# A change to a kernel

A Trainium2 kernel in Tile. Each change is traced through the code before it is run; then its result is given, and at the end why.

## The inputs

From the reference program:

~~~python
D_MODEL = 1024
BATCH = 1
SEQ = 512
DEPTH = 2
MEM_LEN = 256
EPS = 1e-6
NEG_INF = -1e30
FORCE_SCORE = 1e4
CONV_CH = 512
CONV_WIDTH = 31
NSA_HEADS = 8
NSA_KV_GROUPS = 2
NSA_HEAD_DIM = 64
CMP_BLOCK = 32
CMP_STRIDE = 16
CMP_HIDDEN = 256
SLC_BLOCK = 64
N_SELECT = 16
WINDOW = 512
NSA_QBLOCK = 64
MLA_HEADS = 4
Q_RANK = 384
KV_RANK = 256
QK_NOPE = 128
QK_ROPE = 64
V_DIM = 128
ROPE_THETA = 10000.0
ATTN_QBLOCK = 128
REL_BUCKETS = 32
REL_MAX_DIST = 128
XATTN_HEADS = 4
XATTN_HEAD_DIM = 128
FFN_HIDDEN = -(-8 * D_MODEL // (3 * 256)) * 256
IN_SIZES = (2 * CONV_CH, NSA_HEADS * NSA_HEAD_DIM, 6 * NSA_KV_GROUPS * NSA_HEAD_DIM, 3 * NSA_HEADS, Q_RANK, KV_RANK, QK_ROPE, 3 * D_MODEL)
IN_COLS = 2 * CONV_CH + NSA_HEADS * NSA_HEAD_DIM + 6 * NSA_KV_GROUPS * NSA_HEAD_DIM + 3 * NSA_HEADS + Q_RANK + KV_RANK + QK_ROPE + 3 * D_MODEL
kernel_name = 'hybrid_conformer_nsa_mla_block'
~~~

The reference program's inputs, by name, type and shape:

~~~text
x: float32 [1, 512, 1024]
mem: float32 [1, 256, 1024]
positions: int32 [1, 512]
rel_bias: float32 [32, 8]
norm_mix: float32 [2, 1024]
norm_xattn: float32 [2, 1024]
norm_mem: float32 [2, 1024]
norm_ffn: float32 [2, 1024]
norm_final: float32 [1024]
w_in: float32 [2, 1024, 6104]
conv_w: float32 [2, 31, 512]
conv_b: float32 [2, 512]
conv_ln_g: float32 [2, 512]
conv_ln_b: float32 [2, 512]
w_branch_conv: float32 [2, 512, 1024]
cmp_pos_k: float32 [2, 32, 64]
cmp_w1_k: float32 [2, 2048, 256]
cmp_b1_k: float32 [2, 256]
cmp_w2_k: float32 [2, 256, 64]
cmp_pos_v: float32 [2, 32, 64]
cmp_w1_v: float32 [2, 2048, 256]
cmp_b1_v: float32 [2, 256]
cmp_w2_v: float32 [2, 256, 64]
w_branch_nsa: float32 [2, 512, 1024]
mla_norm_q: float32 [2, 384]
mla_norm_kv: float32 [2, 256]
w_uq: float32 [2, 384, 768]
w_ukv: float32 [2, 256, 1024]
w_branch_mla: float32 [2, 512, 1024]
w_out: float32 [2, 1024, 1024]
w_xq: float32 [2, 1024, 512]
w_xkv: float32 [2, 1024, 1024]
w_xo: float32 [2, 512, 1024]
w_gate_up: float32 [2, 1024, 5632]
w_down: float32 [2, 2816, 1024]
~~~

## The kernel

This version passes the check below. Parts that the changes do not touch are left out, as marked.

~~~python
import math
from contextlib import ExitStack, nullcontext
from functools import partial
from itertools import chain, cycle, islice, product as pairs
import concourse.bass as bass
import concourse.tile as tile
from concourse import mybir
from concourse._compat import with_exitstack
F32 = mybir.dt.float32
F32R = mybir.dt.float32r
I32 = mybir.dt.int32
AF = mybir.ActivationFunctionType
OP = mybir.AluOpType
PSUM = bass.MemoryType.PSUM
DRAM = bass.MemoryType.DRAM
L = 2
T = 512
D = 1024
NT = T // 128
KD = D // 128
MEM = 256
EPS = 1e-6
NEG = -1e30
CH = 512
TAPS = 31
HEADS = 8
NCMP = 31
FFN = 2816
NBIAS = 640
Z_A, Z_B, Z_Q = 0, 512, 1024
Z_KC, Z_VC, Z_KS, Z_VS, Z_KW, Z_VW = 1536, 1664, 1792, 1920, 2048, 2176
Z_G, Z_CQ, Z_CKV, Z_KR = 2304, 2328, 2712, 2968
Z_M = 3032
def pieces(value, bits, n):
    out = []
    for _ in range(n - 1):
        e = math.frexp(value)[1]
        step = 2.0 ** (e - bits)
        part = math.floor(value / step) * step
        out.append(part)
        value -= part
    return out + [value]
@with_exitstack
def kernel_body(ctx, tc, x, mem, positions, rel_bias, norm_mix, norm_xattn, norm_mem, norm_ffn, norm_final,
# ... lines 45 to 50 left out
    low = ctx.enter_context(tc.tile_pool(name="low", bufs=1))
    cst = ctx.enter_context(tc.tile_pool(name="cst", bufs=1))
    sb = ctx.enter_context(tc.tile_pool(name="sb", bufs=1))
    odd = ctx.enter_context(tc.tile_pool(name="odd", bufs=1))
    ps = ctx.enter_context(tc.tile_pool(name="ps", bufs=1, space=PSUM))
    dr = ctx.enter_context(tc.tile_pool(name="dr", bufs=1, space=DRAM))
    BUFS = {"op": 36, "P": 6, "PTh": 2, "PTl": 2, "raw": 2, "wh": 3, "wl": 3, "o8": 1, "u": 2, "ca": 4, "BT": 2,
            "st": 16, "st2": 8, "gB": 1, "vec": 1, "kc": 1, "vc": 1, "g24": 1, "rst": 1, "vT": 1, "gm": 2}
    PBUFS = {"mm": 3, "pv": 1, "s": 2, "t": 2}
    ODD = {"u", "st2", "vT", "g24", "rst"}
    def new(tag, shape=(128, 512), dt=F32, name=None):
        return (odd if tag in ODD else sb).tile(list(shape), dt, name=name or tag, tag=tag, bufs=BUFS[tag])
    def bank(tag, name=None):
        return ps.tile([128, 512], F32, name=name or f"ps_{tag}", tag=tag, bufs=PBUFS[tag])
    def f(ap):
        return ap.bitcast(F32)
    end = object()
    def mm3(o, lh, ll, rh, rl, start, stop):
        nc.tensor.matmul(o, lh, rh, start=start, stop=False)
        nc.tensor.matmul(o, lh, rl, start=False, stop=False)
        tick(nc.tensor.matmul(o, ll, rh, start=False, stop=stop))
    def hilo(hi, lo, src, scale=None):
        if scale is None:
            nc.scalar.copy(hi, src)
            nc.vector.tensor_tensor(lo, src, f(hi), op=OP.subtract)
        else:
            nc.scalar.activation(hi, src, AF.Copy, scale=scale)
            nc.vector.scalar_tensor_tensor(lo, src, scale, f(hi), op0=OP.mult, op1=OP.subtract)
    def load(parts):
        raw = new("raw", (128, 2048))
        for view, src in parts(raw):
            nc.sync.dma_start(view, src)
        return raw
    def unit(src, shape):
        n = math.prod(shape)
        h = new("wh", (128, 1024), F32R)
        l = new("wl", (128, 1024), F32R)
        names = " ".join("abc"[:len(shape)])
        kw = dict(zip("abc", shape))
        hv = h[:, :n].rearrange(f"p ({names}) -> p {names}", **kw) if len(shape) > 1 else h[:, :n]
        lv = l[:, :n].rearrange(f"p ({names}) -> p {names}", **kw) if len(shape) > 1 else l[:, :n]
        hilo(hv, lv, src)
        return hv, lv
    def fm_blocks(w, cols, kt):
        per = 2048 // (kt * 128)
        for i in range(0, len(cols), per):
            c = cols[i:i + per]
            n = len(c)
            def parts(raw):
                rv = raw[:, :kt * n * 128].rearrange("p (k c) -> p k c", k=kt)
                j = 0
                while j < n:
                    e = j + 1
                    while e < n and c[e] == c[e - 1] + 128:
                        e += 1
                    yield (rv[:, :, j * 128:e * 128],
                           w[:, c[j]:c[j] + (e - j) * 128].rearrange("(k p) c -> p k c", p=128))
                    j = e
            raw = load(parts)
            rv = raw[:, :kt * n * 128].rearrange("p (k c) -> p k c", k=kt)
            for j in range(n):
                yield unit(rv[:, :, j * 128:(j + 1) * 128], (kt, 128))
    def fm_steps(o, wu, xs, kt, cols=((0, 512),)):
        wh, wl = wu
        for c0, c1 in cols:
            for k in range(kt):
                yield
                xh, xl = xs(k)
                mm3(o[:, c0:c1], wh[:, k, :], wl[:, k, :], xh[:, c0:c1], xl[:, c0:c1], k == 0, k == kt - 1)
    def run(steps):
        for _ in steps:
            pass
    def fm_gemm(*args):
        run(fm_steps(*args))
    mhalf = low.tile([128, 8], F32, name="mhalf")
    nc.vector.memset(mhalf, -0.5)
    warm = low.tile([128, 8], F32, name="warm")
    seen = low.tile([128, 1], F32, name="seen")
# ... lines 129 to 131 left out
    pos_i = low.tile([128, NT], I32, name="pos_i")
    pos_f = low.tile([128, NT], F32, name="pos_f")
    freq = low.tile([128, 56], F32, name="freq")
    ident = cst.tile([128, 128], F32, name="ident")
    ones = cst.tile([128, 128], F32, name="ones")
# ... lines 137 to 140 left out
    xd = dr.tile([T, D], F32, name="xd")
    vd = dr.tile([HEADS, NBIAS], F32, name="vd")
    md = dr.tile([4, 128, 2 * MEM], F32, name="md")
    hTh = cst.tile([128, KD, T], F32R, name="hTh")
    hTl = cst.tile([128, KD, T], F32R, name="hTl")
    def hx(k):
        return hTh[:, k, :], hTl[:, k, :]
    def rows_bcast(src, n):
        return bass.AP(tensor=src.tensor, offset=src.offset, ap=[[0, 128], [1, n]])
    def load_gain(vec):
        g = new("gB", (128, D))
        nc.scalar.dma_start(g, rows_bcast(vec, D))
        return g
    def rstd_of(ss, n):
        r = new("st", (128, 8), name="rs")
        if n == 2:
            nc.vector.scalar_tensor_tensor(r[:, 0:1], ss[:, 0:1], EPS, ss[:, 1:2], op0=OP.add, op1=OP.add)
        else:
            nc.vector.tensor_scalar(r[:, 0:1], ss[:, 0:1], EPS, None, op0=OP.add)
        latest["power"] = nc.gpsimd.tensor_tensor(r[:, 1:2], r[:, 0:1], mhalf[:, 0:1], op=OP.pow)
        return r[:, 1:2]
    def rstd_refined(ss):
        r = new("st", (128, 8), name="rs")
        v, s, a, t, w = (r[:, i:i + 1] for i in range(5))
        nc.vector.scalar_tensor_tensor(v, ss[:, 0:1], EPS, ss[:, 1:2], op0=OP.add, op1=OP.add)
        nc.scalar.activation(s, v, AF.Sqrt)
        nc.vector.reciprocal(a, s)
        nc.vector.scalar_tensor_tensor(t, a, v, a, op0=OP.mult, op1=OP.mult)
        nc.vector.scalar_tensor_tensor(w, t, -3.0, a, op0=OP.add, op1=OP.mult)
        return w
    def square(ss, halves, hn, i):
        hn[i] = new("P", name="hn")
        nc.scalar.activation(hn[i], halves[i], AF.Square, scale=1.0 / 32.0, accum_out=ss[:, i:i + 1])
    def second_squared(halves):
        ss, hn = new("st", (128, 8), name="ss"), {}
        square(ss, halves, hn, 1)
        return ss, hn
    def norm_rows(halves, g, begun=None):
        ss, hn = begun or (new("st", (128, 8), name="ss"), {})
        for i in range(2):
# ... lines 181 to 187 left out
                latest["normed"] = nc.vector.scalar_tensor_tensor(hn[i], xh, r, g[:, i * 512:(i + 1) * 512],
                                                                  op0=OP.mult, op1=OP.mult)
        return [hn[i] for i in range(2)]
    def turn(src, n):
        tp = bank("t")
        for c in range(n):
            nc.tensor.transpose(tp[:, c * 128:(c + 1) * 128], src[:, c * 128:(c + 1) * 128], ident)
        return tp
    def norm_to_hT(halves, g, t, keep=None):
        for turned in norm_then_turn(halves, g, t, keep):
            turned(None)
    def norm_then_turn(halves, g, t, keep=None, begun=None):
        def turned(i, h, product):
            with tc.issue_after(product.ins) if product else nullcontext():
                tp = turn(h, 4).rearrange("p (k c) -> p k c", k=4)
            if keep is not None:
                for dst, k in keep[i]:
                    nc.scalar.copy(dst[:, :, t * 128:(t + 1) * 128], tp[:, k:k + dst.shape[1], :])
            hilo(hTh[:, 4 * i:4 * i + 4, t * 128:(t + 1) * 128], hTl[:, 4 * i:4 * i + 4, t * 128:(t + 1) * 128], tp)
        return [partial(turned, i, h) for i, h in enumerate(norm_rows(halves, g, begun))]
    def turn_next(turns):
        for turned in turns.pop(0) if turns else ():
            turned(latest["product"])
    def first_tokens(x, g, raws):
        keep = tc.keep_in_program_order
        factors, hn, banks, ws = {}, {}, {}, {}
        def factor(t):
            ss = new("st", (128, 8), name="ss")
            hn[t] = [new("P", name="hn") for _ in range(2)]
            for c in range(2):
                keep(nc.scalar.activation(hn[t][c], x(t)[c], AF.Square, scale=1.0 / 32.0, accum_out=ss[:, c:c + 1]))
            r = new("st", (128, 8), name="rs")
            keep(nc.vector.scalar_tensor_tensor(r[:, 0:1], ss[:, 0:1], EPS, ss[:, 1:2], op0=OP.add, op1=OP.add))
            nc.gpsimd.tensor_tensor(r[:, 1:2], r[:, 0:1], mhalf[:, 0:1], op=OP.pow)
            factors[t] = r[:, 1:2]
        def normed(t, c):
            keep(nc.vector.scalar_tensor_tensor(hn[t][c], x(t)[c], factors[t], g[:, c * 512:(c + 1) * 512],
                                                op0=OP.mult, op1=OP.mult))
        def kept_split(hi, lo, src):
            keep(nc.scalar.copy(hi, src))
            keep(nc.vector.tensor_tensor(lo, src, f(hi), op=OP.subtract))
        def turned(t, c):
            k, s = slice(4 * c, 4 * c + 4), slice(t * 128, (t + 1) * 128)
            kept_split(hTh[:, k, s], hTl[:, k, s], turn(hn[t][c], 4).rearrange("p (k c) -> p k c", k=4))
        def weights(i):
            h, lo = (new(w, (128, 1024), F32R)[:, 0:688].rearrange("p (k c) -> p k c", k=2) for w in ("wh", "wl"))
            kept_split(h, lo, raws[i // 2][:, i % 2 * 2:i % 2 * 2 + 2, :])
            return [(2 * i + j, h[:, j, :], lo[:, j, :]) for j in range(2)]
# ... lines 236 to 258 left out
    def show(name, ap, view=None):
        if dbg is not None and name in dbg:
            dst = dbg[name] if view is None else view(dbg[name])
            nc.sync.dma_start(dst, ap)
    cosT = cst.tile([128, NT, 32], F32, name="cosT")
    sinT = cst.tile([128, NT, 32], F32, name="sinT")
    nsinT = cst.tile([128, NT, 32], F32, name="nsinT")
# ... lines 266 to 290 left out
    def bias_rows():
        rb = new("st", (128, 8), name="rb")[0:33]
        nc.vector.memset(rb, NEG)
        nc.sync.dma_start(rb[0:32], rel_bias)
        for c0, c1 in ((0, 512), (512, NBIAS)):
            oh = new("ca", name="oh")
            nc.sync.dma_start(oh[0:33, 0:c1 - c0], c_onehot[:, c0:c1])
            v = bank("s")
            nc.tensor.matmul(v[0:HEADS, 0:c1 - c0], rb, oh[0:33, 0:c1 - c0], start=True, stop=True)
            s = new("ca", name="vs")
            nc.vector.tensor_copy(s[0:HEADS, 0:c1 - c0], v[0:HEADS, 0:c1 - c0])
            nc.scalar.dma_start(vd[:, c0:c1], s[0:HEADS, 0:c1 - c0])
    def back(ap, first, step, n):
        return bass.AP(tensor=ap.tensor, offset=ap.offset + first, ap=[list(x) for x in ap.ap[:-1]] + [[-step, n]])
    def tm_gemm(accs, units, ks, kt, ahead, turns):
        held = []
        def run(group, t):
            for k, wh, wl in group:
                xh, xl = ks(k)
                xh, xl = xh[:, t * 128:(t + 1) * 128], xl[:, t * 128:(t + 1) * 128]
                o = accs[t][:, 0:wh.shape[-1]]
                nc.tensor.matmul(o, xh, wh, start=k == 0, stop=False)
                nc.tensor.matmul(o, xh, wl, start=False, stop=False)
                latest["product"] = nc.tensor.matmul(o, xl, wh, start=False, stop=k == kt - 1)
# ... lines 315 to 326 left out
    def stack_q(dst, src, odd, scale):
        a, b = (slice(64, 128), slice(0, 64)) if odd else (slice(0, 64), slice(64, 128))
        nc.scalar.activation(dst[a], src[a], AF.Copy, scale=scale)
        nc.vector.scalar_tensor_tensor(dst[b], src[a], scale, f(dst[a]), op0=OP.mult, op1=OP.subtract)
    def stack_k(da, db, src, second):
        r = slice(64, 128) if second else slice(0, 64)
        o = slice(0, 64) if second else slice(64, 128)
        nc.scalar.copy(da[r], src[r])
        nc.scalar.copy(da[o], src[r])
        nc.vector.tensor_tensor(db[r], src[r], f(da[r]), op=OP.subtract)
        nc.scalar.copy(db[o], db[r])
    def summed(l):
        W, V = w_gate_up[l], w_down[l]
        n, rows = FFN - 256, 64
        up = {i: dr.tile([512, n], F32, name=f"up{l}_{i}") for i in (0, 2)}
        down = {i: dr.tile([128, FFN // 256, 512], F32, name=f"down{l}_{i}") for i in range(4)}
        def added(s, w):
            for dst, src in ((0, w[1][0]), (2, w[0][0]), (1, w[0][0]), (3, w[0][1])):
                if dst in s:
                    yield s[dst], src, None
            for dst, src in ((0, w[1][1]), (2, w[1][0]), (1, s[0]), (3, s.get(1))):
                if dst in s:
                    yield s[dst], src, OP.add
        def steps():
            for r, c in pairs(range(0, 512, rows), (0, n // 2)):
                yield from added({i: t[r:r + rows, c:c + n // 2] for i, t in up.items()},
                                 [[W[q + r:q + r + rows, o + 256 + c:o + 256 + c + n // 2] for q in (0, 512)]
                                  for o in (0, FFN)])
            for j in range(FFN // 256):
                yield from added({i: t[:, j, :] for i, t in down.items()},
                                 [[V[(2 * j + e) * 128:(2 * j + e + 1) * 128, o:o + 512] for e in range(2)]
                                  for o in (0, 512)])
        return up, down, steps()
    latest = {}
    paced = {"due": 0.0, "rate": 0.0, "issued": 0, "steps": iter(()), "halted": False}
    def tick(product):
        latest["product"] = product
        paced["due"] += paced["rate"]
        if paced["due"] >= 1.0 and not paced["halted"]:
            paced["due"] -= 1.0
            for dst, src, op in islice(paced["steps"], 1):
                paced["issued"] += 1
                d = nc.gpsimd.dma_start(dst, src, accum_op=op) if op else nc.gpsimd.dma_start(dst, src)
                tc.add_manual_dep(d.ins, product.ins.name, mybir.DependencyInfo(
                    mybir.DependencyClass.Sync, mybir.DependencyReason.DATA), reason="paced")
    def mix(l, x_src, g_mix, x_now, more_x, spill_x, turns):
        W = w_in[l]
        def tm_load(k0, n=4, between=lambda: None):
            def parts(raw):
                rv = raw[:, :4 * 344].rearrange("p (k c) -> p k c", k=4)
                for k in range(0, 4, n):
                    for j, c0, c1 in ((0, Z_VS, Z_KW), (128, Z_VW, Z_CQ), (280, Z_KR, Z_M)):
                        yield (rv[:, k:k + n, j:j + c1 - c0],
                               W[(k0 + k) * 128:(k0 + k + n) * 128, c0:c1].rearrange("(k p) c -> p k c", p=128))
                    if k == 0:
                        between()
            return load(parts)[:, :4 * 344].rearrange("p (k c) -> p k c", k=4)
# ... lines 384 to 408 left out
        def x_units():
            n = KD // len(tm_raw)
            for i, rv in enumerate(tm_raw):
                for k in range(0, n, 2):
                    if l == 0 and i * n + k < 6:
                        continue
                    h, lo = unit(rv[:, k:k + 2, :], (2, 344))
                    yield [(i * n + k + j, h[:, j, :], lo[:, j, :]) for j in range(2)]
# ... lines 417 to 434 left out
        V = [new("op", (128, 4, 128), F32R, name="V") for t in range(NT)]
        def rope(dst, src, n, t):
            s4 = src.rearrange("p h (q d) -> p h q d", q=2)
            d4 = dst.rearrange("p h (q d) -> p h q d", q=2)
            tmp = new("P", name="rt")
            nc.vector.tensor_tensor(tmp[:, 0:n * 64].rearrange("p (h d) -> p h d", d=32),
                                    src.rearrange("p h (q d) -> p (h q) d", q=2),
                                    cosT[:, t, None, :].to_broadcast([128, 2 * n, 32]), op=OP.mult)
            nc.vector.tensor_tensor(d4[:, :, 0, :], s4[:, :, 1, :],
                                    nsinT[:, t, None, :].to_broadcast([128, n, 32]), op=OP.mult)
            nc.vector.tensor_tensor(d4[:, :, 1, :], s4[:, :, 0, :],
                                    sinT[:, t, None, :].to_broadcast([128, n, 32]), op=OP.mult)
            nc.vector.tensor_tensor(dst, dst, tmp[:, 0:n * 64].rearrange("p (h d) -> p h d", h=n), op=OP.add)
# ... lines 448 to 488 left out
        for i, wu in enumerate(fm_blocks(W, [Z_CQ, Z_CQ + 128, Z_CQ + 256, Z_CKV, Z_CKV + 128], KD)):
# ... lines 490 to 500 left out
        X = {}
        K2 = {}
        Q2 = [None] * HEADS
        blocks = fm_blocks(W, [Z_KC, Z_KS, Z_KW, Z_VC] + [Z_Q + 128 * i for i in range(4)], KD)
        def projected(then, *args):
            p = bank("mm")
            yield from fm_steps(p, next(blocks), hx, KD)
            then(p, *args)
# ... lines 509 to 529 left out
        def stacked_keys(p, b):
            for g in range(2):
                K2[b, g] = (new("op", dt=F32R), new("op", dt=F32R))
                stack_k(*K2[b, g], p, g == 1)
        def stacked_queries(p, h):
            for o in range(2):
                Q2[h + o] = new("op", dt=F32R)
                stack_q(Q2[h + o], p, o == 1, 0.125)
# ... lines 538 to 568 left out
        def compress_out(i):
# ... lines 570 to 590 left out
            yield
            o = bank("mm")
            if i == 0:
                for k in range(2):
# ... lines 595 to 608 left out
        def pump(n):
            for _ in range(n):
                next(filler, None)
        def until(part):
            while part not in done:
                next(filler)
        def braid(main, other):
            while True:
                for _ in range(2):
                    if next(main, end) is end:
                        return
                    yield
                if next(other, end) is not end:
                    yield
        kn = [None] * 4
        Vm = [None] * NT
        rq = [load(lambda raw: [(raw[:, 0:1152].rearrange("p (k c) -> p k c", k=3),
                                 w_uq[l][:, c:c + 384].rearrange("(k p) c -> p k c", p=128))])
              [:, 0:1152].rearrange("p (k h c) -> p k h c", k=3, h=2) for c in (0, 384)]
# ... lines 628 to 632 left out
        def queries(h0):
            wn = unit(rq[h0 // 2][:, :, :, 0:128], (3, 2, 128))
            for h in range(h0, h0 + 2):
                p = bank(next(idle))
                c = h - h0
                for k in range(3):
                    mm3(p, wn[0][:, k, c, :], wn[1][:, k, c, :], cqT[k][0], cqT[k][1], k == 0, k == 2)
                qn[h] = (new("op", dt=F32R), new("op", dt=F32R))
                hilo(qn[h][0], qn[h][1], p)
# ... lines 642 to 660 left out
        def keys(h):
            p = bank(next(idle))
            for k in range(2):
                c = slice(k * 512 + h * 128, k * 512 + (h + 1) * 128)
                mm3(p, wk[0][0][:, c], wk[0][1][:, c], ckvT[k][0], ckvT[k][1], k == 0, k == 1)
            kn[h] = (new("op", dt=F32R), new("op", dt=F32R))
            kf = new("P", name="kf")
            nc.vector.tensor_tensor(kf, p, rk, op=OP.mult)
            hilo(kn[h][0], kn[h][1], kf)
        def values():
            for t in range(NT):
                p = bank(next(idle))
                s = slice(t * 128, (t + 1) * 128)
                for k in range(2):
                    c = slice(k * 512, (k + 1) * 512)
                    mm3(p, ckvT[k][0][:, s], ckvT[k][1][:, s], wk[1][0][:, c], wk[1][1][:, c], k == 0, k == 1)
                Vm[t] = (new("op", dt=F32R), new("op", dt=F32R))
                hilo(Vm[t][0], Vm[t][1], p, rst[:, 4 + t:5 + t])
# ... lines 679 to 683 left out
        def head_scores(h):
            P = [None] * NT
            for i in range(NT - 1, -1, -1):
                n = (i + 1) * 128
                q = slice(i * 128, (i + 1) * 128)
                S = bank("s")
# ... lines 690 to 732 left out
        def conv_stats(t):
            tp = bank("mm")
            for m in range(4):
                nc.tensor.transpose(tp[:, m * 128:(m + 1) * 128], us[m][:, t * 128:(t + 1) * 128], ident)
# ... lines 737 to 748 left out
        def conv_swish(m):
            tp = bank("mm")
            for t in range(NT):
                nc.tensor.transpose(tp[:, t * 128:(t + 1) * 128], cn[t][:, m * 128:(m + 1) * 128], ident)
            y = new("ca", name="cy")
            th = new("u", (128, T + TAPS - 1), name="cth")
            nc.scalar.activation(y, tp, AF.Identity, bias=lb[:, m:m + 1], scale=lg[:, m:m + 1])
            nc.scalar.activation(th[:, 0:T], tp, AF.Tanh, bias=hb[:, 4 + m:5 + m], scale=hb[:, m:m + 1])
            nc.vector.scalar_tensor_tensor(y, th[:, 0:T], 1.0, y, op0=OP.add, op1=OP.mult)
            cS.append((new("op", dt=F32R), new("op", dt=F32R)))
            hilo(cS[m][0], cS[m][1], y, 0.5)
        def split4(src):
            r = []
            for k in range(4):
                r.append((new("op", dt=F32R), new("op", dt=F32R)))
                hilo(r[k][0], r[k][1], src[k])
            return r
        acc = []
        fin = []
        def merge_steps(b, w, act):
            blocks = fm_blocks(W, [Z_M + b * D + 128 * m for m in range(KD)], KD)
            def gate():
                p = bank("mm")
                yield from fm_steps(p, next(blocks), hx, KD)
                gt = new("gm")
                nc.scalar.activation(gt, p, AF.Tanh, scale=0.5)
                ahead.append(gt)
            ahead = []
            yield from gate()
            for m in range(KD):
                if m + 1 < KD:
                    yield from gate()
                if m % 4 == 0:
                    raw = load(lambda raw: [(raw.rearrange("p (k c) -> p k c", k=4),
                                             w[:, m * 128:m * 128 + 512].rearrange("(k p) c -> p k c", p=128))])
                    rv = raw.rearrange("p (k c) -> p k c", k=4)
# ... lines 785 to 787 left out
                e = m % 2 * 128
                y = bank("mm")
                for k in range(4):
                    yield
                    mm3(y, wh[:, k, e:e + 128], wl[:, k, e:e + 128], act[k][0], act[k][1], k == 0, k == 3)
                gt = ahead.pop(0)
                if b == 2:
                    acc.append(new("op", name="acc"))
# ... lines 796 to 805 left out
        def begin(g, i):
            if g not in tables:
                tables[g] = []
                for r in range(2):
                    tab = new("gB" if g == 1 and r == 0 else "BT", (128, 2, 512))
                    nc.sync.dma_start(tab, bass.AP(tensor=vd.tensor, offset=vd.offset + (4 * g + 2 * r) * NBIAS,
                                                   ap=[[1, 128], [NBIAS, 2], [1, 512]]))
                    tables[g].append(tab)
            return g24[:, i, g * 12:(g + 1) * 12].rearrange("p (h b) -> p h b", b=3), tables[g]
        def compressed_scores(g, i):
# ... lines 816 to 819 left out
            S = bank("s")
# ... lines 821 to 823 left out
            A = new("P", name="Pc")
# ... lines 825 to 844 left out
        def branch_scores(g, i, b, hs):
# ... lines 846 to 853 left out
            P = []
            for h0 in range(0, m, per):
                group = range(h0, min(h0 + per, m))
                S = bank("s")
# ... lines 858 to 878 left out
        def compressed_mix(g, i, P):
# ... lines 880 to 884 left out
            hilo(pc[0:32], pc[32:64], tp[0:32])
            def product():
                until("values")
                pump(2)
                pvs[g, i] = bank("pv")
                nc.tensor.matmul(pvs[g, i], vc[:, g, :], pc, start=True, stop=False)
            yield product
        def branch_mix(g, i, b, hs, P):
            m = len(hs)
            per = 4 // m
            for j0 in range(0, i + 1, per):
# ... lines 896 to 904 left out
                def products(js=js, ph=ph, pl=pl):
                    o = pvs[g, i][:, hs[0] * 128:(hs[0] + m) * 128]
                    last = b == 1 and js[-1] == i and hs[-1] == 3
                    for j in js:
                        c = slice((j - js[0]) * m * 128, (j - js[0] + 1) * m * 128)
                        nc.tensor.matmul(o, V[j][:, 2 * b + g, :], ph[:, c], start=False, stop=False)
                        nc.tensor.matmul(o, V[j][:, 2 * b + g, :], pl[:, c], start=False, stop=last and j == i)
                    if last:
                        mixture(g, i)
                yield products
        def mixture(g, i):
            q = slice(i * 128, (i + 1) * 128)
            pv = pvs[g, i]
            if not o_nsa:
                o_nsa.append(new("o8", (128, 4, T), name="o_nsa"))
            half = new("P", name="oh")
            nc.scalar.copy(half[0:64], pv[64:128])
            hv = half.rearrange("p (m o c) -> p m o c", m=2, o=2)
            vv = pv.rearrange("p (m o c) -> p m o c", m=2, o=2)
            for o in range(2):
                nc.vector.tensor_tensor(o_nsa[0][o * 64:(o + 1) * 64, 2 * g:2 * g + 2, q], vv[0:64, :, o, :],
                                        hv[0:64, :, o, :], op=OP.add)
        def work():
# ... lines 928 to 946 left out
            third = conv_steps(2)
            yield from islice(third, 8)
            next(out_v)
            done.update(("values", "group 1"))
            yield from third
            yield from conv_steps(3)
            jobs = {84 + 3 * t: (conv_stats, t) for t in range(NT)} | {99 + 3 * m: (conv_swish, m) for m in range(4)}
            for n, _ in enumerate(chain(merge_steps(2, w_branch_mla[l], o_mla), merge_steps(0, w_branch_conv[l], cS))):
                if n in jobs:
                    yield
# ... lines 957 to 961 left out
        queries(2)
        kv_raw = load(lambda raw: [(raw.rearrange("p (k c) -> p k c", k=2),
                                    w_ukv[l].rearrange("(k p) c -> p k c", p=128))])
        filler = work()
        means = bank(next(idle))
        for i, q in enumerate(sq):
            for t in range(NT):
                nc.tensor.matmul(means[:, i * 4 + t:i * 4 + t + 1], q[:, t * 128:(t + 1) * 128], ones[:, 0:1],
# ... lines 970 to 988 left out
        def turned(m):
            tp = bank(next(idle))
            for t in range(NT):
                nc.tensor.transpose(tp[:, t * 128:(t + 1) * 128], qrot[t][:, m * 128:(m + 1) * 128], ident)
            for o in range(2):
                qpe[2 * m + o] = new("op", dt=F32R)
                stack_q(qpe[2 * m + o], tp, o == 1, 1.0)
# ... lines 996 to 1010 left out
        def start(n):
            nonlocal started
            while started < min(n, len(units)):
                P = None
                scores, _, args = units[started]
                for P in scores(*args):
                    yield
                ready.append(P)
                started += 1
        paced["rate"] = 0.17
        for _ in start(1):
            pump(3)
        def products():
            pass
        for u, (_, mix, args) in enumerate(units):
            scores = start(u + 2 if u < 3 else u + 3)
            for now in mix(*args, ready[u]):
# ... lines 1028 to 1034 left out
        show(f"o_nsa{l}", o_nsa[0])
        run(filler)
        paced["rate"] = 0.17
        run(merge_steps(1, w_branch_nsa[l], split4([o_nsa[0][:, k, :] for k in range(4)])))
        return fin, vT[:, 173:181]
    def raw_halves():
        return cycle([v[:, i] for v in [new("raw", (128, 2, 1024)) for _ in range(2)] for i in range(2)])
    def row_units(w, kt):
        places = raw_halves()
        for k in range(kt):
            v = next(places)
            nc.sync.dma_start(v, w[k * 128:(k + 1) * 128, :])
            h, lo = unit(v, (1024,))
            yield k, h, lo
    def residual(acts, kt, w, xs, after, tail=2, then={}, quiet=False):
        tags = ("t", "t", "s", "s", "mm", "mm", "mm", "pv")
        accs = [bank(tag) for tag in tags]
        held = []
        def tokens(a, t):
            if len(a.shape) == 3:
                return a[:, t // 2, t % 2 * 128:(t % 2 + 1) * 128]
            return a[:, t * 128:(t + 1) * 128]
        def run(group, t):
            for c in range(2):
                for k, wh, wl in group:
                    xh, xl = (tokens(a, t) for a in acts(k))
                    o = accs[2 * t + c]
                    r = slice(c * 512, (c + 1) * 512)
                    nc.tensor.matmul(o, xh, wh[:, r], start=k == 0, stop=False)
                    nc.tensor.matmul(o, xh, wl[:, r], start=False, stop=False)
                    tick(nc.tensor.matmul(o, xl, wh[:, r], start=False, stop=k == kt - 1))
        for u in row_units(w, kt):
            then.get(u[0], lambda: None)()
            held.append(u)
            if len(held) > tail:
                g = [held.pop(0)]
                for t in range(NT):
                    run(g, t)
        paced["halted"] = quiet
        for t in range(NT):
            run(held, t)
            for c in range(2):
                nc.vector.tensor_tensor(xs[t][c], xs[t][c], accs[2 * t + c], op=OP.add)
            after(t)
        paced["halted"] = False
    def load_x(src, xs, tiles=range(NT), queues=(nc.sync, nc.sync)):
        for t in tiles:
            hs = []
            for c in range(2):
                h = new("op", name="x")
                latest["x"] = queues[c].dma_start(h, src[t * 128:(t + 1) * 128, c * 512:(c + 1) * 512])
                hs.append(h)
            xs.append(hs)
        return xs
    def down_residual(W, sums, kept, xs, more_x, before, after, turns, hold):
        N = len(kept)
# ... lines 1091 to 1094 left out
        def split(v):
            h, lo = (new("op", (128, 2, 256), F32R, name=n)[:, 0:v.shape[1], :] for n in ("th", "tl"))
            hilo(h, lo, v)
            return h, lo
        def fourth(n):
            v = new("P", (128, 2, 256), name="t2")[:, 0:b11[n].shape[1], :]
            nc.vector.scalar_tensor_tensor(v, b11[n], -1.0, b22[n], op0=OP.mult, op1=OP.subtract)
            return split(v)
        parts = [(quarters[0][:, :, low[0]], lambda n: None), (quarters[1][:, :, low[0]], fourth), (sums[1], lambda n: split(b12[n])),
                 (sums[2], lambda n: split(b21[n])), (quarters[1][:, :, low[1]], lambda n: split(b11[n])),
                 (sums[0], lambda n: split(b22[n])), (sums[3], lambda n: None)]
        tags = (("t", "t"), ("s", "s"), ("mm", "mm"), ("mm", "pv"), ("t", "t"), ("s", "s"), ("mm", "mm"))
        U = [None] * 2
        def add(o, a, b, op=OP.add):
            nc.vector.tensor_tensor(o, a, b, op=op)
        def later(o, a, op=OP.add):
            tc.cur_priority += 100000
            add(o, o, a, op)
            tc.cur_priority -= 100000
        def done(i, t, p):
            x, y = xs[t], xs[2 + t]
            if i == 0:
                U[t] = new("op", name="U")
# ... lines 1118 to 1139 left out
        side = e11
        places = latest["places"] = raw_halves()
        for i, (w, ahead) in enumerate(parts):
            accs = [bank(tag) for tag in tags[i]]
            then = []
            def run(n, u, t):
                for k in range(u[0].shape[1]):
                    j = 2 * n + k
                    xh, xl = (v[:, k, t * 128:(t + 1) * 128] for v in side[n])
                    nc.tensor.matmul(accs[t], xh, u[0][:, k, :], start=j == 0, stop=False)
                    nc.tensor.matmul(accs[t], xh, u[1][:, k, :], start=False, stop=False)
                    tick(nc.tensor.matmul(accs[t], xl, u[0][:, k, :], start=False, stop=j == nj - 1))
            held = []
            for n in range(N):
# ... lines 1154 to 1159 left out
                if n + hold < N:
                    for t in range(2):
                        run(*held[0], t)
                    held = []
                elif i < 6 or n == N - 1:
                    for t in range(2):
                        for h in held:
                            run(*h, t)
                    held = []
                if i == 5 and n in (2, 3):
                    turn_next(turns)
            if i == 0:
                more_x()
# ... lines 1173 to 1176 left out
            else:
                side = then
    def spill(xs):
        for t in range(NT):
            for c in range(2):
                nc.gpsimd.dma_start(xd[t * 128:(t + 1) * 128, c * 512:(c + 1) * 512], xs[t][c])
    xin = x[0]
    x_src = xin
    xs = load_x(xin, [], (0,), (nc.sync, nc.scalar))
    with tc.issue_after(latest["x"].ins):
        g_mix = load_gain(norm_mix[0])
        asked = nc.scalar.dma_start(ident, c_ident)
    with tc.issue_after(asked.ins):
        nc.scalar.activation(warm, mhalf, AF.Square)
    sums, down_sums, paced["steps"] = summed(0)
    turns = []
    for l in range(L):
        fin, g_mem = mix(l, x_src, g_mix, lambda t: xs[t], lambda tiles: load_x(xin, xs, tiles), lambda: spill(xs), turns)
        xs = load_x(x_src, [])
        mT = [(new("op", dt=F32R), new("op", dt=F32R)) for _ in range(4)]
        if l == 0:
# ... lines 1198 to 1221 left out
        def mx(k):
            return [w[:, (k % 2) * 256:(k % 2 + 1) * 256] for w in mT[k // 2]]
        g_x = load_gain(norm_xattn[l])
        def normed(t):
            turns.append(norm_then_turn(xs[t], g_x, t))
            if t > 1:
                turn_next(turns)
        residual(lambda k: fin[k], KD, w_out[l], xs, normed)
        show(f"xmix{l}_0", xs[0][0])
        kx = [(new("PTh", dt=F32R, name="kx"), new("PTl", dt=F32R, name="kx")) for _ in range(2)]
        for h, wu in enumerate(fm_blocks(w_xkv[l], [128 * h for h in range(4)], KD)):
            p = bank("mm")
            for k in range(KD):
                a, b = mx(k)
                mm3(p[:, 0:256], wu[0][:, k, :], wu[1][:, k, :], a, b, k == 0, k == KD - 1)
            c = slice((h % 2) * 256, (h % 2 + 1) * 256)
            hilo(kx[h // 2][0][:, c], kx[h // 2][1][:, c], p[:, 0:256])
            turn_next(turns)
        qx = []
        blocks = fm_blocks(w_xq[l], [128 * h for h in range(4)], KD)
        def queries():
            p = bank("mm")
            fm_gemm(p, next(blocks), hx, KD)
            qx.append((new("op", dt=F32R, name="qx"), new("op", dt=F32R, name="qx")))
            hilo(qx[-1][0], qx[-1][1], p)
        sc = 128 ** -0.5
        def probabilities(m):
            P = []
            for i in range(NT):
                q = slice(i * 128, (i + 1) * 128)
                S = bank("s")
# ... lines 1253 to 1270 left out
            return P
        ox = []
        def mixed(m, P):
            for o in range(2):
                h = 2 * m + o
                pv = bank("pv")
                for t in range(2):
                    tp = bank("t")
                    c = o * 256 + t * 128
                    for i in range(NT):
                        nc.tensor.transpose(tp[:, i * 128:(i + 1) * 128], P[i][:, c:c + 128], ident)
                    ph, pl = new("ca", dt=F32R, name="phx"), new("ca", dt=F32R, name="plx")
                    hilo(ph, pl, tp)
                    hc = slice(h * 128, (h + 1) * 128)
                    mm3(pv, vx[t][0][:, hc], vx[t][1][:, hc], ph, pl, t == 0, t == 1)
                ox.append((new("op", dt=F32R, name="ox"), new("op", dt=F32R, name="ox")))
                hilo(ox[h][0], ox[h][1], pv)
        g_f = load_gain(norm_ffn[l])
        queries()
        queries()
        queries()
        P0 = probabilities(0)
        queries()
        vx = [(new("op", dt=F32R, name="vx"), new("op", dt=F32R, name="vx")) for _ in range(2)]
        pm = [bank("mm"), bank("mm")]
        for k0 in range(0, KD, 4):
            raw = load(lambda raw: [(raw.rearrange("p (k c) -> p k c", k=4),
                                     w_xkv[l][k0 * 128:(k0 + 4) * 128, 512:1024].rearrange("(k p) c -> p k c", p=128))])
            rv = raw.rearrange("p (k c) -> p k c", k=4)
            for k1 in range(0, 4, 2):
                wh, wl = unit(rv[:, k1:k1 + 2, :], (2, 512))
                for k2 in range(2):
                    k = k0 + k1 + k2
                    a, b = mx(k)
                    for t in range(2):
                        s = slice(t * 128, (t + 1) * 128)
                        mm3(pm[t], a[:, s], b[:, s], wh[:, k2, :], wl[:, k2, :], k == 0, k == KD - 1)
        for t in range(2):
            hilo(vx[t][0], vx[t][1], pm[t])
        mixed(0, P0)
        P1 = probabilities(1)
        mixed(1, P1)
        hlow = new("o8", (128, 4, 512), name="hlow")
        hhigh = [new("BT", (128, 2, 512), name="hhigh") for _ in range(2)]
        keep = [[(hlow, 0)], [(hhigh[0], 0), (hhigh[1], 2)]]
        last = l == L - 1
        residual(lambda k: ox[k], 4, w_xo[l], xs, lambda t: norm_to_hT(xs[t], g_f, t, keep), quiet=last)
        with tc.issue_after(latest["power"].ins) if last else nullcontext():
            spill(xs)
        show(f"xx{l}_0", xs[0][0])
        assert paced["issued"] >= 64
        paced["rate"] = 0.07
        g_next = load_gain(norm_final if last else norm_mix[l + 1])
        plain = iter(["op"] * 12 + ["u"] * 2 + ["o8"] * 4 + ["BT"] * 4)
        halved = iter(["op"] * 8 + ["ca"] * 4 + ["PTh", "PTl"] * 2 + ["gm"] * 2 + ["h"] * 4)
        quarter = iter([h[:, k:k + 2, 256:512] for h in (hTh, hTl) for k in (0, 2)])
        shared = {"o8": [], "BT": []}
        def home(tags, dt):
            tag = next(tags)
            if tag == "h":
                return next(quarter)
            if tag in shared:
                if not shared[tag]:
                    n = 4 if tag == "o8" else 2
                    t = new(tag, (128, n, 2, 256), dt, name="a4")
                    shared[tag] += [t[:, i] for i in range(n)]
                return shared[tag].pop(0)
            if tag == "u":
                return new("u", (128, T + TAPS - 1), dt, name="au")[:, 0:T].rearrange("p (j c) -> p j c", j=2)
            return new(tag, (128, 2, 256), dt, name="a")
        kept = []
        def act_slot(m):
            if m % 4 == 0:
                kinds = [(plain, F32)] * 2 + [(halved, F32R)] * 2
                if m + 4 <= FFN // 128:
                    group = [[home(*kind) for kind in kinds] for _ in range(2)]
                else:
                    group = [[t[:, i:i + 1, :] for t in (home(*kind) for kind in kinds[::2]) for i in range(2)]
                             for _ in range(2)]
                kept.append(group)
            return [v[:, m % 4 // 2, :] for v in kept[-1][m % 2]]
        def keep_act(m, a, b, sign=1.0):
            d = act_slot(m)
            for i in range(2):
                q = slice(i * 256, (i + 1) * 256)
                nc.vector.scalar_tensor_tensor(d[i], a[:, q], sign, b[:, q], op0=OP.mult, op1=OP.mult)
            hilo(d[2], d[3], d[0])
            if m % 4 == 3 or m == FFN // 128 - 1:
                (b11, b12), (b21, b22) = (h[0:2] for h in kept[-1])
                tc.cur_priority += 100000
                nc.vector.tensor_tensor(b11, b11, b12, op=OP.subtract)
                nc.vector.tensor_tensor(b21, b22, b21, op=OP.subtract)
                nc.vector.tensor_tensor(b21, b21, b11, op=OP.add)
                nc.vector.tensor_tensor(b12, b22, b12, op=OP.subtract)
                tc.cur_priority -= 100000
        q0, q1 = slice(0, 256), slice(256, 512)
        rT = [[None] * 4 for _ in range(4)]
        def token_sums(kk):
            k2 = slice(2 * kk, 2 * kk + 2)
            r11, r12 = hlow[:, k2, q0], hlow[:, k2, q1]
            r21, r22 = hhigh[kk][:, :, q0], hhigh[kk][:, :, q1]
            t = [new("P", (128, 2, 256), name="t") for _ in range(4)]
            tc.cur_priority += 100000
            nc.vector.tensor_tensor(t[0], r11, r12, op=OP.subtract)
            nc.vector.tensor_tensor(t[2], r22, r12, op=OP.subtract)
            nc.vector.scalar_tensor_tensor(t[1], t[0], -1.0, r22, op0=OP.mult, op1=OP.subtract)
            nc.vector.scalar_tensor_tensor(t[3], t[1], -1.0, r21, op0=OP.mult, op1=OP.subtract)
            for i in range(4):
                h, lo = new("op", (128, 2, 256), F32R, name="rh"), new("op", (128, 2, 256), F32R, name="rl")
                hilo(h, lo, t[i])
                for k in range(2):
                    rT[i][2 * kk + k] = h[:, k, :], lo[:, k, :]
            tc.cur_priority -= 100000
        token_sums(0)
        cols = [0, 128, FFN, FFN + 128]
        pg = {}
        for i, wu in enumerate(fm_blocks(w_gate_up[l], cols, KD)):
            m = i % 2
            p = bank("mm")
            fm_gemm(p, wu, hx, KD, ((0, 256), (256, 512)))
            if i < 2:
                s = new("P", name="sg")
                act_ins = nc.scalar.activation(s, p, AF.Silu)
                pg[m] = s
                if i == 0:
                    with tc.issue_after(act_ins.ins):
                        token_sums(1)
            else:
                keep_act(m, pg[m], p)
        def columns(w, c, k0, k1):
            return w[k0 * 128:k1 * 128, c:c + 256].rearrange("(k p) c -> p k c", p=128)
        def product(o, w, j, xs4):
            c = slice(j * 128, (j + 1) * 128)
            for k in range(4):
                xh, xl = xs4(k)
                mm3(o, w[0][:, k, c], w[1][:, k, c], xh, xl, k == 0, k == 3)
        def twice(v):
            return v[:, None, :].to_broadcast([128, 2, 256])
        def halves(v):
            return v.rearrange("p (a b) -> p a b", a=2)
        x11 = lambda k: (hTh[:, k, q0], hTl[:, k, q0])
        x21 = lambda k: (hTh[:, 4 + k, q0], hTl[:, 4 + k, q0])
        x22 = lambda k: (hTh[:, 4 + k, q1], hTl[:, 4 + k, q1])
        side = lambda i: lambda k: rT[i][k]
        W = w_gate_up[l]
        raws = raw_halves()
        def fetch(w, c, k0):
            v = next(raws).rearrange("p (k c) -> p k c", k=4)
            nc.sync.dma_start(v, columns(w, c, k0, k0 + 4))
            return v
        def split(v):
            return unit(v, (4, 256))
        for m in range(2, FFN // 128, 2):
            c = m * 128
            p1 = [bank("mm") for _ in range(2)]
            p26 = [bank("t") for _ in range(2)]
            p75 = [bank("s") for _ in range(2)]
            p43 = [bank("mm"), bank("pv")]
            ka, kb, g = ([new("P", name="k") for _ in range(2)] for _ in range(3))
            gate0 = fetch(W, c, 0)
            u = split(gate0)
            for j in range(2):
                product(p1[j][:, q0], u, j, x11)
                nc.scalar.copy(g[j][:, q0], p1[j][:, q0])
            s01 = fetch(sums[0], c - 256, 0)
            u = split(s01)
            for j in range(2):
                product(p75[j][:, q1], u, j, side(0))
            gate1 = fetch(W, c, 4)
            u = split(gate1)
            nc.vector.tensor_tensor(s01, s01, gate0, op=OP.add)
            for j in range(2):
                product(p26[j][:, q0], u, j, x21)
            u = split(s01)
            nc.vector.tensor_tensor(gate1, gate1, s01, op=OP.add)
            for j in range(2):
                product(p26[j][:, q1], u, j, side(1))
                nc.vector.tensor_tensor(halves(ka[j]), halves(p26[j]), twice(g[j][:, q0]), op=OP.add)
            u = split(gate1)
            for j in range(2):
                product(p43[j][:, q1], u, j, x22)
            u = split(fetch(sums[2], c - 256, 0))
            for j in range(2):
                product(p75[j][:, q0], u, j, side(2))
                nc.vector.tensor_tensor(halves(kb[j]), halves(p75[j]), twice(ka[j][:, q1]), op=OP.add)
                nc.vector.tensor_tensor(ka[j][:, q1], p75[j][:, q1], kb[j][:, q0], op=OP.add)
                nc.scalar.activation(ka[j][:, q0], ka[j][:, q0], AF.Silu)
            u = split(fetch(W, FFN + c, 4))
            for j in range(2):
                product(p43[j][:, q0], u, j, side(3))
                nc.vector.tensor_tensor(g[j], p43[j], kb[j], op=OP.add)
                nc.scalar.activation(g[j][:, q1], g[j][:, q1], AF.Silu)
                keep_act(m + j, g[j], ka[j], -1.0)
        assert not list(paced["steps"])
        if not last:
            sums, next_down, paced["steps"] = summed(1)
            paced["issued"], paced["rate"] = 0, 0.0
            def before(t):
                pass
            def after(t):
                turns.append(norm_then_turn(xs[t], g_next, t, begun=begun.get(t)))
        else:
            def before(t):
                begun[t] = second_squared(xs[t])
                scaled[t] = new("ca", name="xg")
                if t == 2:
                    nc.vector.tensor_tensor(scaled[t], xs[t][1], g_next[:, 512:1024], op=OP.mult)
                else:
                    nc.vector.scalar_tensor_tensor(scaled[t], xs[t][1], -0.5, g_next[:, 512:1024], op0=OP.mult, op1=OP.mult)
                    nc.scalar.activation(warm[:, 0:1], begun[t][0][:, 1:2], AF.Sqrt)
            def after(t):
                rows = slice(t * 128, (t + 1) * 128)
                if t < 2:
                    for c, h in enumerate(norm_rows(xs[t], g_next)):
                        nc.sync.dma_start(out[0, rows, c * 512:(c + 1) * 512], h)
                    return
                ss, hn = begun[t]
                square(ss, xs[t], hn, 0)
                r = rstd_of(ss, 2) if t == 2 else rstd_refined(ss)
                nc.vector.scalar_tensor_tensor(hn[0], xs[t][0], r, g_next[:, 0:512], op0=OP.mult, op1=OP.mult)
                if t == 2:
                    nc.vector.tensor_scalar(g_next[:, 0:512], g_next[:, 0:512], -0.5, None, op0=OP.mult)
                nc.sync.dma_start(out[0, rows, 0:512], hn[0])
                nc.scalar.activation(hn[1], scaled[t], AF.Copy, scale=r)
                nc.scalar.dma_start(out[0, rows, 512:1024], hn[1])
        xs, begun, scaled = [], {}, {}
        down_residual(w_down[l], down_sums, kept, xs, lambda: load_x(xd, xs), before, after, turns, 3 if last else 2)
        if not last:
            down_sums = next_down
        x_src = xd
        g_mix = g_next
_INS = ['x', 'mem', 'positions', 'rel_bias', 'norm_mix', 'norm_xattn', 'norm_mem', 'norm_ffn', 'norm_final',
        'w_in', 'conv_w', 'conv_b', 'conv_ln_g', 'conv_ln_b', 'w_branch_conv',
        'cmp_pos_k', 'cmp_w1_k', 'cmp_b1_k', 'cmp_w2_k', 'cmp_pos_v', 'cmp_w1_v', 'cmp_b1_v', 'cmp_w2_v',
        'w_branch_nsa', 'mla_norm_q', 'mla_norm_kv', 'w_uq', 'w_ukv', 'w_branch_mla', 'w_out',
        'w_xq', 'w_xkv', 'w_xo', 'w_gate_up', 'w_down']
_OUTS = [((1, T, D), 'float32')]
def constants():
# ... lines 1509 to 1525 left out
def kernel(**inputs):
# ... lines 1527 to 1534 left out
    for name, a in given.items():
        a = _np.ascontiguousarray(a)
        arrays[f"in_{name}_dram"] = a
        args.append(nc.dram_tensor(f"in_{name}_dram", a.shape, _mybir.dt.from_np(a.dtype), kind="ExternalInput").ap())
    for i, (shape, dtype) in enumerate(_OUTS):
        dt = _mybir.dt.from_np(_np.dtype(dtype))
        args.append(nc.dram_tensor(f"out_{i}_dram", shape, dt, kind="ExternalOutput").ap())
# ... lines 1542 to 1546 left out
~~~

## The check

Each version is built for the chip and then run in the instruction-level simulator with its race detector on. The run must end, and the outputs must be finite and agree with the reference within bounds. A version can fail by a data race, a semaphore race, a deadlock, NaN or inf, wrong values, a read of memory that it has not written, or a refusal by the build. The simulator fills memory that was never written with NaN and refuses most reads of bytes that still belong to an earlier tile. Tile gives a tile its slot at its first write; tiles of one tag take their slots in the order in which the code first writes them, while other ready work may be reordered; a deadlock over slots is found when the kernel is built.

## Change 1, to the kernel above

~~~diff
--- before.py
+++ after.py
@@ -1314,7 +1314,12 @@
         hhigh = [new("BT", (128, 2, 512), name="hhigh") for _ in range(2)]
         keep = [[(hlow, 0)], [(hhigh[0], 0), (hhigh[1], 2)]]
         last = l == L - 1
-        residual(lambda k: ox[k], 4, w_xo[l], xs, lambda t: norm_to_hT(xs[t], g_f, t, keep), quiet=last)
+        def normed(t):
+            if last and t > 1:
+                turns.extend(norm_then_turn(xs[t], g_f, t, keep))
+            else:
+                norm_to_hT(xs[t], g_f, t, keep)
+        residual(lambda k: ox[k], 4, w_xo[l], xs, normed, quiet=last)
         with tc.issue_after(latest["power"].ins) if last else nullcontext():
             spill(xs)
         show(f"xx{l}_0", xs[0][0])
@@ -1384,10 +1389,25 @@
         token_sums(0)
         cols = [0, 128, FFN, FFN + 128]
         pg = {}
-        for i, wu in enumerate(fm_blocks(w_gate_up[l], cols, KD)):
+        blocks = fm_blocks(w_gate_up[l], cols, KD)
+        begun = []
+        if last:
+            for wu in islice(blocks, 2):
+                begun.append((bank("mm"), wu))
+                for k, _ in enumerate(fm_steps(*begun[-1], hx, KD, ((0, 256),))):
+                    if k in (4, 6):
+                        turns.pop(0)(latest["product"])
+            begun = [(p, fm_steps(p, wu, hx, KD, ((256, 512),))) for p, wu in begun]
+        def blockwise():
+            for p, rest in begun:
+                run(rest)
+                yield p
+            for wu in blocks:
+                p = bank("mm")
+                fm_gemm(p, wu, hx, KD, ((0, 256), (256, 512)))
+                yield p
+        for i, p in enumerate(blockwise()):
             m = i % 2
-            p = bank("mm")
-            fm_gemm(p, wu, hx, KD, ((0, 256), (256, 512)))
             if i < 2:
                 s = new("P", name="sg")
                 act_ins = nc.scalar.activation(s, p, AF.Silu)
~~~

### Trace

1. The diff, hunk by hunk.
   - Hunk 1: the callback of the second `residual` becomes `normed(t)`. In the last layer (l = 1), t = 2 and 3 call `norm_then_turn` and put its partials in `turns`. Other tokens call `norm_to_hT` at once. It touches P tiles `hn`, bank tag "t", `hTh`/`hTl`, `hlow` (tag o8) and `hhigh` (tag BT).
   - Hunk 2: with `last`, the first two `fm_blocks` units run columns 0:256 first, calling the deferred turns at k = 4 and 6, and then 256:512. It touches tag "mm" (3 banks) and "wh"/"wl" (3 each). `blockwise()` yields the banks to the old loop body.

2. Does `turns` hold exactly what `turns.pop(0)(latest["product"])` expects? The first `residual` appends four lists and its callback pops two (t = 2, 3). The four `turn_next(turns)` calls in the `kx` loop pop the other two and then find nothing. So `turns` is empty before the second `residual`. `turns.extend` then adds partials (2,0), (2,1), (3,0), (3,1). Two units with pops at k = 4 and 6 take all four, in that order. Each takes one argument, `product`, which matches `turned(i, h, product)`. The counts agree, and at i == 5 of `down_residual` the list is empty, where `turn_next` does nothing.

3. Does the split product read `hTh` too early? `fm_steps` with `((0, 256),)` reads `xh[:, 0:256]`, which is tokens 0 and 1, written by the immediate `norm_to_hT`. At enumerate value 4 the matmuls for k = 0..3 have been traced, and the pop lands between them and k = 4. The second pass over 256:512 comes from `blockwise()`, after all four pops, so tokens 2 and 3 are then written in `hTh`/`hTl`. This place closes.

4. Does starting a second group in the same bank lose the first? The 256:512 group starts with `start=True` at k = 0. The Trainium skill's PSUM page says `first_mm` clears bits of the whole bank, not data, and the 0:256 group has ended by then. Its results stay. The second unit's group is in another bank. No loss.

5. Are there enough banks and weight slots? `begun` holds two "mm" banks of 3 and two `wh`/`wl` pairs of 3. `per` = 2048 // 1024 = 2, so `islice(blocks, 2)` consumes exactly one raw load. The third unit takes the third slot, and the fourth waits for unit 0, whose 256:512 products are traced before it. "t" has two banks, each freed by its copies.

6. Can the P tag (6 slots) lock? `hn` of tokens 2 and 3 now hold 4 slots while `token_sums(0)` wants four `t` tiles, first written in the order t[0], t[2], t[1], t[3]. The first two take the remaining slots. t[1] needs another slot, and t[0] cannot give one because t[1] reads it. The transposes of `hn` for (2,0) read only `hn` and `ident`, and follow a product over tokens 0 and 1 that needs no P tile. Once they run, that slot frees for t[1]. The transposes for (2,1) go to the other "t" bank and free one for t[3]. The copy into `hlow` waits only for the reads by t[0] and t[2], which have slots. No cycle appears in the printed lines.

7. Who writes the kept copies `hlow` and `hhigh` before their first read? Their only printed writer is inside `turned`: `nc.scalar.copy(dst[:, :, t * 128:(t + 1) * 128], tp[:, k:k + dst.shape[1], :])`. For t = 0 and 1 these are columns 0:256, and for t = 2 and 3 columns 256:512. In layer 1 the latter now run only inside the new `if last:` block.

8. Where is the first reader? The context line `token_sums(0)` stands before `cols = [0, 128, FFN, FFN + 128]`, and hence before the new block. It evaluates `r11, r12 = hlow[:, k2, q0], hlow[:, k2, q1]` with `q1 = slice(256, 512)`. Its first instruction is `nc.vector.tensor_tensor(t[0], r11, r12, op=OP.subtract)`. With kk = 0 it reads `hlow[:, 0:2, 256:512]`, and `hhigh[0][:, :, 256:512]` follows through `r22`. In the old code all four tokens' turns were traced inside `residual`. Now tokens 2 and 3 are not yet traced here.

9. Could the scheduler save this by placing the reads late? `tc.cur_priority += 100000` delays the instructions among ready work. Dependencies follow the traced order, though: the read comes first, so the later copy into `hlow` must wait for it (write after read). On every legal order t[0] is computed before token 2 or 3 reaches `hlow`. `issue_after` adds only edges to the product, and none that reverses this.

10. What do those bytes hold? `hlow` is a fresh "o8" tile in the single slot that `o_nsa` used earlier in the layer, and its columns 256:512 have no write under the name `hlow`. `hhigh[0]` likewise sits in a BT slot used earlier in the layer. The simulator refuses most reads of bytes that still belong to an earlier tile. In layer 0 the branch is not taken, so that layer is unaffected.

11. Is `token_sums(1)` affected? It is called after the silu on the first yielded bank, after all four pops, so `hlow` k 2:4 and `hhigh[1]` are complete. Only the kk = 0 call is early.

12. Weighing: slots, banks, the `turns` count and the column-split product close. The early `token_sums(0)` is certain on every schedule in layer 1. The forecast is a refused read of `hlow[:, 0:2, 256:512]`, still the bytes of `o_nsa`, at the subtraction into t[0]. Wrong values would be only its consequence had the read been allowed.

Verdict before the run: it reads memory that it has not written, or goes out of bounds (chance of passing: 3 in 100).

### Result

The version read memory that it had not written, or went out of bounds.

~~~text
RuntimeError: Attempt to read data for sbuf tensor hlow_15765 (id: 2150) accessed memory that's potentially conflicting with
  - o_nsa_12453 (line 62, id: 1679)
~~~

## Trying a fix

Step 8 names this read: the refused tensor hlow_15765 is `hlow`, and o_nsa_12453 is the earlier tile of tag "o8". Moving `token_sums(0)` behind the four pops supplies the missing copies and keeps the deferral. `token_sums(1)` already stands behind them.

~~~diff
--- before.py
+++ after.py
@@ -1387,5 +1387,4 @@
                     rT[i][2 * kk + k] = h[:, k, :], lo[:, k, :]
             tc.cur_priority -= 100000
-        token_sums(0)
         cols = [0, 128, FFN, FFN + 128]
         pg = {}
@@ -1399,4 +1398,5 @@
                         turns.pop(0)(latest["product"])
             begun = [(p, fm_steps(p, wu, hx, KD, ((256, 512),))) for p, wu in begun]
+        token_sums(0)
         def blockwise():
             for p, rest in begun:
~~~

All four deferred turns now precede the reads of `hlow` and `hhigh[0]`, so columns 256:512 are written first. In layer 0 no instruction lies between the old and the new place. The order of P and "op" tiles stays: `hn`, `t`, `sg`, and `rh`/`rl` before the activations. The remaining risk is a build deadlock from the deferred transposes or left-out lines of `norm_rows`; the counts of slots and banks speak against it. Chance of passing: 88 in 100.

The patched version passed the check.

The run confirms that the order of the calls was the fault and that the risk of a deadlock did not come true in the build; the patched version was not run on a chip. The patch cures the fault and keeps the deferred turns and the split product. It gives up the tracing of `token_sums(0)` ahead of the first two units' 0:256 products in the last layer. The printed code shows no other place to mend.

## Why change 1 failed

Tile takes dependencies from the order in which the code issues the accesses, so a copy issued after a read can only wait for it, whatever `tc.cur_priority` says. Before the change, `residual` issued all four tokens' copies before `token_sums(0)`, and that protected the read.

By the code a chip would be harmed: nothing orders the copies before the read, so the entries of `rT` made with kk = 0 would be built partly from attention output and old "BT" contents, giving wrong sums. Not run.

The trace in hindsight. The forecast was right, with the right cause. Step 8 decided it by finding the context line `token_sums(0)` ahead of the new block; step 9 closed the escape through priorities, and step 10 named the earlier tile. The recounts hold: four pops (two units, k = 4 and 6), columns 256:512 for tokens 2 and 3, one raw load for two units, four of six P slots held.

Step 2's "So `turns` is empty before the second `residual`" rests partly on left-out lines of `mix` and `tm_gemm`, which take layer 0's turns. The patched version, which keeps the pops, the split product and the slot counts, settles the doubts of steps 2 to 5 for the simulator. Step 6 concerned the early call, which the patched version moves.

To carry over. When a change defers the callbacks that fill a tile, list every side output they write (here the `keep` copies into `hlow` and `hhigh`) and check that each reader of the bytes they write still comes after the deferred calls in code order. A reader of other bytes of the same tile, such as the 0:256 products on `hTh`, may stay ahead of them.
